# A change to a kernel

A Trainium2 kernel in Tile. Each change is traced through the code before it is run; then its result is given, and at the end why.

## The inputs

From the reference program:

~~~python
D_MODEL = 1024
BATCH = 1
SEQ = 512
DEPTH = 1
N_META = 16
D_SSD = D_MODEL
D_CONF = D_MODEL
D_MIX = D_SSD + D_CONF
SSD_HEADDIM = 64
SSD_HEADS = D_SSD // SSD_HEADDIM
SSD_GROUPS = 4
SSD_HPG = SSD_HEADS // SSD_GROUPS
SSD_STATE = 128
SSD_CONV = 4
SSD_CHUNK = 128
D_XBC = D_SSD + 2 * SSD_GROUPS * SSD_STATE
CONF_KERNEL = 31
D_IN = D_SSD + D_XBC + SSD_HEADS + 2 * D_CONF
PEER_HEADS = 8
PEER_NKEYS = 128
PEER_EXPERTS = PEER_NKEYS * PEER_NKEYS
PEER_DKEY = 256
PEER_TOPK = 16
PEER_BLOCK = 256
EPS = 1e-5
HEAD_DIM = 64
N_Q_HEADS = 8
N_KV_HEADS = 2
Q_REP = N_Q_HEADS // N_KV_HEADS
ATTN_WIDTH = N_Q_HEADS * HEAD_DIM
KV_WIDTH = N_KV_HEADS * HEAD_DIM
WINDOW = 128
ATTN_BLOCK = 128
N_GMLP_GROUPS = 8
GMLP_WIDTH = D_MODEL - ATTN_WIDTH
GMLP_GROUP_DIM = GMLP_WIDTH // N_GMLP_GROUPS
CHUNK = 128
MIX_WIDTH = ATTN_WIDTH + GMLP_WIDTH
IN_WIDTH = ATTN_WIDTH + 2 * KV_WIDTH + 2 * GMLP_WIDTH
N_EXPERTS = 32
TOP_K = 4
D_FF = D_MODEL
SWIGLU_LIMIT = 7.0
SWIGLU_ALPHA = 1.702
def setup_inputs(seed=0):
    out = dict(first_inputs(seed))
    for name, value in second_inputs(seed + 1).items():
        if name != "x":
            out[name + "_2"] = value
    return out
def setup_inputs(seed=0):
    import zlib
    import numpy as np
    out = dict(_drawn_inputs(seed))
    spreads = {}
    factors = {'ssd_conv_b': 2.778,
     'ssd_D': 10.657,
     'conf_conv_b': 3.146,
     'conf_ln_g': 2.779,
     'conf_ln_b': 5.152,
     'b_in_2': 3.62,
     'sinks_2': 49.815,
     'ln_v_g_2': 6.527,
     'ln_v_b_2': 24.121,
     'b_spatial_2': 4.153,
     'b_router_2': 4.347,
     'b_gate_2': 8.0,
     'b_up_2': 8.0,
     'b_down_2': 6.364,
     'ln2_b_2': 2.852,
     'ssd_norm_w': 2.751,
     'norm_ffn_w': 2.884,
     'b_out_2': 2.699}
    for name, (base, spread) in spreads.items():
        noise = np.random.default_rng([zlib.crc32(name.encode()), seed]).standard_normal(out[name].shape)
        drawn = base * np.exp(spread * noise) if base else spread * noise
        out[name] = __import__('jax').numpy.asarray(drawn.astype(out[name].dtype))
    for name, factor in factors.items():
        out[name] = (out[name] * factor).astype(out[name].dtype)
    return out
~~~

## The kernel

This version passes the check below. Parts that the changes do not touch are left out, as marked.

~~~python
from contextlib import ExitStack
import numpy as np
import concourse.bass as bass
import concourse.tile as tile
from concourse import mybir
F32 = mybir.dt.float32
F32R = mybir.dt.float32r
BF = mybir.dt.bfloat16
I32 = mybir.dt.int32
U32 = mybir.dt.uint32
AF = mybir.ActivationFunctionType
OP = mybir.AluOpType
# ... lines 13 to 30 left out
def layout(i):
# ... lines 32 to 37 left out
    for j in range(8):
        cols.append(np.arange(3088 + 128 * j, 3088 + 128 * (j + 1)))
        cols.append(np.arange(4112 + 128 * j, 4112 + 128 * (j + 1)))
    cols.append(np.arange(2048, 3072))
    cols.append(np.arange(1024, 2048))
# ... lines 43 to 69 left out
    for n in ("gate", "up", "down"):
# ... lines 71 to 83 left out
FUSE, GF = 104, 3.0
# ... lines 85 to 89 left out
class K:
# ... lines 91 to 94 left out
    def pool(self, st, name, bufs=1, space=None, side=None):
# ... lines 96 to 98 left out
        return st.enter_context(self.tc.tile_pool(name=name, bufs=bufs, **kw))
# ... lines 100 to 172 left out
    def phase_a(self):
# ... lines 174 to 177 left out
        mid = self.pool(st, "mid")
        xbc = mid.tile([128, 16, 528], F32, name="xbc")
        zt = mid.tile([128, 4, 1024], F32, name="zt")
        dts = mid.tile([128, 5, 16], F32, name="dts")
        dta = mid.tile([128, 5, 16], F32, name="dta")
        nacs, ea, dd, cd = (mid.tile([128, 5, 16], F32, name=q) for q in ("nacs", "ea", "dd", "cd"))
# ... lines 184 to 209 left out
        def wsplit(i):
            if i < 40:
                HL[i] = self.split(ip, W.pop(i), [128, 1024], "w", bufs=3, lo_eng=nc.gpsimd)
            elif i < 42:
                ks = slice(4 * (i - 40), 4 * (i - 39))
                w = W.pop(i).rearrange("p (k f) -> p k f", k=4)
# ... lines 216 to 277 left out
        def tap():
            while dve:
                g = dve.pop(0)
# ... lines 281 to 293 left out
        def offload(n):
            while n and pool:
                c = next(pool[0], None)
                if c is None:
                    pool.pop(0)
# ... lines 299 to 311 left out
        def chunk(i):
            hi, lo = HL.pop(i)
# ... lines 314 to 319 left out
        def conf(j, pa, pg):
# ... lines 321 to 338 left out
            def on_pool():
# ... lines 340 to 354 left out
                summed.append(j)
                yield 1
            dve.append(on_dve())
            pool.append(on_pool())
# ... lines 359 to 391 left out
        for n in range(2):
            pz = [self.bank("pz") for _ in range(4)]
            for kk in range(4):
# ... lines 395 to 398 left out
                hi, lo = HL.pop(i)
# ... lines 400 to 493 left out
        XT, BT, CB, XD, XW, LL, SS, Y = {}, {}, {}, {}, {}, {}, {}, {}
        def trans(c):
# ... lines 496 to 498 left out
            for q in (2, 0, 1):
                if q == 2 and c == 4:
                    continue
# ... lines 502 to 529 left out
        def state(c):
            n = SP5[c][2]
            Sn = SS[c + 1] = sp.tile([128, 1024], F32, name="S", bufs=2)
            S = SS.get(c)
            for g in range(2):
# ... lines 535 to 540 left out
                if S is None:
                    nc.vector.tensor_copy(Sn[:, gs], p)
                else:
                    nc.gpsimd.tensor_mul(v3(Sn)[:, 8 * g:8 * g + 8], v3(S)[:, 8 * g:8 * g + 8],
                                         bc(cd, c)[:, 8 * g:8 * g + 8])
                    nc.vector.tensor_add(Sn[:, gs], Sn[:, gs], p)
        def ymm(c, g):
            _, o, n = SP5[c]
            L = LL.pop((c, g))
# ... lines 550 to 600 left out
        at = [0]
# ... lines 602 to 608 left out
        def csteps(n):
            while at[0] < min(n, 28):
# ... lines 611 to 621 left out
                w = CF.pop(i)
# ... lines 623 to 868 left out
    def gather_tile(self, xn, t, idx, gate):
        nc, A = self.nc, self.A
        hs = self.h[:, t]
        seq = [("d", 0)]
        for hd in range(8):
            seq += [("d", hd + 1)] if hd < 7 else []
            seq += [("u", hd)]
        items = [(c, hd, k) for c, hd in seq for k in range(16)]
        act, bufs = {}, {}
        issued = 0
        for i, (c, hd, k) in enumerate(items):
# ... lines 880 to 886 left out
            u = bufs.pop(i)
            if c == "d":
                if k == 0:
                    act[hd] = self.a_pool.tile([128, 16], F32, name="act", bufs=4)
                nc.vector.scalar_tensor_tensor(u, u, 1.0, xn, op0=OP.mult, op1=OP.mult, accum_out=act[hd][:, k:k + 1])
# ... lines 892 to 898 left out
    def phase_b(self):
# ... lines 900 to 912 left out
        with ExitStack() as st:
# ... lines 914 to 925 left out
            seq = [A["w_q"][j] for j in range(16)] + [A["w_dT"][b] for b in range(FUSE)]
            ups = [A["w_up"][b * 128:(b + 1) * 128] for b in range(128)]
            for b in range(FUSE, 129):
                seq += [A["w_dT"][b]] if b < 128 else []
                seq += [ups[b - 1]] if b > FUSE else []
            seq += ups[:FUSE]
            at = [0]
            def wload(i):
                if i < len(seq):
                    W[i] = bp.tile([128, 1024], F32, name="wf", bufs=4)
                    nc.sync.dma_start(W[i], seq[i])
            def wsplit(i):
                if i < len(seq):
                    HL[i] = self.split(bp, W.pop(i), [128, 1024], "ws", bufs=3, lo_eng=nc.gpsimd)
            def weights():
# ... lines 941 to 944 left out
                return HL.pop(i)
# ... lines 946 to 952 left out
            with ExitStack() as s2:
# ... lines 954 to 963 left out
                xn = [xn0] + [qx.tile([128, 1024], F32, name="xn", bufs=2) for t in range(2)]
                def tsplit(t, q):
                    ts = slice(t * 128, (t + 1) * 128)
                    self.transpose_split(xh[:, :, ts], xl[:, :, ts], xn[t], (q,))
                def norm(t):
                    nc.vector.scalar_tensor_tensor(xn[t], h[:, t], ss[:, t:t + 1], fw, op0=OP.mult, op1=OP.mult)
# ... lines 970 to 978 left out
                def sumsq(t):
                    sq = xn[t] if t < 3 else qp.tile([128, 1024], F32, name="junk")
# ... lines 981 to 998 left out
                xn.append(qx.tile([128, 1024], F32, name="xn", bufs=2))
# ... lines 1000 to 1007 left out
                def first16(j):
# ... lines 1009 to 1011 left out
                    qT = QT.pop(j)
# ... lines 1013 to 1019 left out
                for j in range(16):
                    hi, lo = weights()
                    p = PQ.pop(j, None)
# ... lines 1023 to 1040 left out
            up = None
            v3 = lambda x: x.rearrange("p (b t) -> p b t", t=16)
            def load_g(j):
                GT[j] = up.tile([128, 24, 128], F32, name="G", bufs=2)
                nc.sync.dma_start(GT[j], self.gmap[:, :, j * 128:j * 128 + 128].rearrange("b p f -> p b f"))
            def load_s(j):
                if j < FUSE // 4:
                    S = up.tile([128, 2, 2, 384], F32, name="S", bufs=3)
                    for q in range(4):
                        ST[4 * j + q] = S[:, q // 2, q % 2]
                    nc.sync.dma_start(S.rearrange("p b c t -> p b (c t)"),
                                      self.smap[2 * j:2 * j + 2].rearrange("b p f -> p b f"))
            def ua(b):
                a = up.tile([128, 384], F32, name="ua", bufs=2)
                j = b % 8
                nc.vector.tensor_mul(v3(a), v3(ST.pop(b)), GT[b // 8][:, :, j * 16:(j + 1) * 16])
                return a
            def act(b):
                AA[b] = self.split(up, ua(b), [128, 384], "ua", bufs=3)
# ... lines 1060 to 1073 left out
            for b in range(FUSE):
# ... lines 1075 to 1079 left out
                if up is None and take(side, 3.3 if b < 12 else SR):
                    sr.close()
                    up = self.pool(sr, "up", side="right")
                if up is not None and FUSE // 8 not in GT and b > FUSE - 8:
# ... lines 1084 to 1119 left out
            junk = lambda: up.tile([128, 24, 128], F32, name="G", bufs=2).rearrange("p a b -> p (a b)")[:, :1024]
            rest = [(b, ua(b)) for b in (FUSE - 2, FUSE - 1)]
            for b, a in rest:
                AA[b] = self.split(up, a, [128, 384], "ua", bufs=3)
# ... lines 1124 to 1154 left out
    def cw_split(self, i, dst=None):
# ... lines 1156 to 1160 left out
        w = self.CW.pop(i)
# ... lines 1162 to 1184 left out
    def split(self, pool, src, shape, tag, bufs=2, hi_eng=None, lo_eng=None):
# ... lines 1186 to 1218 left out
    def phase_c(self):
# ... lines 1220 to 1230 left out
        WO = [tuple(wo[0].tile([128, 8, 512], F32R, name=n) for n in ("c_oh0", "c_ol0"))]
# ... lines 1232 to 1274 left out
        def qk(j):
# ... lines 1276 to 1278 left out
            hi, lo = HL.pop(i)
# ... lines 1280 to 1386 left out
        def attn_b(t):
            mh, ml = mix[t] = tuple(rp.tile([128, 8, 128], F32R, name=n, bufs=2) for n in ("c_mh", "c_ml"))
            sm = SM.pop(t)
# ... lines 1390 to 1401 left out
            def pv(i):
                j0, q = grp[i]
                pT = PT.pop(i)
# ... lines 1405 to 1427 left out
        def sgu_b(t):
            mh, ml = mix[t]
            sq = SG.pop(t)
# ... lines 1431 to 1448 left out
        def ln(t):
            r, s = R.pop(t)
            junk = rp.tile([128, 1024], BF, name="c_junk", bufs=1)
            self.ln_tail(rp, h[:, t], r, s, l1g, l1b, junk)
        def store(t):
# ... lines 1454 to 1475 left out
        WO.append(tuple(op.tile([128, 8, 512], F32R, name=n) for n in ("c_oh1", "c_ol1")))
# ... lines 1477 to 1482 left out
        attn_s(2)
        attn_b(0)
        sgu_b(0)
        attn_e(2)
        load_row(l1g, "l1g")
        load_row(l1b, "l1b")
        for k in range(4):
            wout(1, k)
        outp(0, 0)
        attn_b(1)
        sgu_b(1)
        attn_n(2)
        for k in range(4, 8):
            wout(1, k)
        outp(1, 0)
        attn_s(3)
        attn_e(3)
        outp(0, 1)
        ln(0)
        sgu_a(2)
        attn_n(3)
        attn_b(2)
        outp(1, 1)
        store(0)
        sgu_b(2)
        ln(1)
        RT = [self.route(rp, t) for t in range(4)]
        go = lambda t: next(RT[t], None)
        go(0)
        sgu_a(3)
        store(1)
        outp(2, 0)
        go(0)
        attn_b(3)
        go(1)
        sgu_b(3)
        outp(2, 1)
        go(0)
        ln(2)
        go(1)
        outp(3, 0)
        go(1)
        go(2)
        outp(3, 1)
        go(2)
        s6.close()
        s1.close()
        self.open_weights()
        store(2)
        ln(3)
        go(2)
        go(3)
        store(3)
        self.wsplit()
        go(3)
        self.wsplit()
        go(3)
        st.close()
    def early_x(self, t):
        nc = self.nc
        m = self.em[t]
        nc.vector.tensor_scalar(m, self.io128r, self.rank[:, t, 0:1], self.oh[:, t, 0:1], op0=OP.is_equal, op1=OP.mult)
        if t < 2:
            return
        if t == 2:
            self.px = [self.bank("px0"), self.bank("px1")]
        for q in range(0 if t == 2 else 3, t + 1):
            for k in range(8):
                nc.tensor.matmul(self.px[k // 4][:, k % 4 * 128:k % 4 * 128 + 128], self.h[:, q, k * 128:(k + 1) * 128],
                                 self.em[q], start=(q == 0 and k % 4 == 0), stop=(q == 3 and k % 4 == 3))
    def open_weights(self):
        self.wst = ExitStack()
        self.wfp = self.pool(self.wst, "mwf")
        self.wsp = self.pool(self.wst, "mws")
        self.wring = [self.wfp.tile([128, 2, 1024], F32, name=f"m_wf{i}") for i in range(10)]
        big, small = list(range(2, NBIG)), list(range(NBIG, 32))
        self.order = [0, 1]
        while big or small:
            self.order += [q.pop(0) for q in (small, big) if q]
        n = len(self.order)
# ... lines 1563 to 1569 stand in the diff
        self.wfree, self.wq, self.wahead = list(self.wring), [], 0
        self.wnext()
    def pos_of(self, i):
# ... lines 1573 to 1578 stand in the diff
        t = self.wring.pop(0)
        self.wring.append(t)
        return t
    def wnext(self):
        while self.wseq and self.wfree:
            m, i, q = self.wseq.pop(0)
            w = self.wfree.pop(0)
            src = self.A["e_" + m]
            e = self.pos_of(i)
            if e < D0:
                src = src[e, q].rearrange("k p f -> p k f")
            else:
                if e not in self.perm:
                    self.perm[e] = self.nc.values_load(self.ptab[0:1, e:e + 1], engines=[mybir.EngineType.SP],
                                                       min_val=0, max_val=31)
                src = src[bass.ds(self.perm[e], 1), q].rearrange("o k p f -> p (o k) f")
            self.nc.sync.dma_start(w, src)
            self.wq.append([w, self.is_big(i), q % 2 or m == "gate", None, self.is_wide(i)])
    def wsplit(self):
        nc = self.nc
        e = next((e for e in self.wq if e[1] and e[3] is None), None)
        if e is None or self.wahead == WAHEAD:
            return
        w = e[0]
        wh = self.wsp.tile([128, 2, 1024], F32R, name="m_wh", bufs=WAHEAD)
        wl = self.wsp.tile([128, 2, 1024], F32R, name="m_wl", bufs=WAHEAD)
        for k2 in range(2):
            nc.scalar.copy(wh[:, k2], w[:, k2])
            eng = nc.gpsimd if e[2] and k2 else nc.vector
            eng.tensor_tensor(wl[:, k2], w[:, k2], wh[:, k2], op=OP.subtract)
        e[3] = (wh, wl, w)
        self.wahead += 1
        if not e[4]:
            self.wfree.append(w)
            self.wnext()
    def wtake(self):
        return self.wq.pop(0)
    def wdone(self, e):
        if e[1]:
            self.wahead -= 1
        if not e[1] or e[4]:
            self.wfree.append(e[0])
            self.wnext()
        self.wsplit()
    def route_init(self, st):
        nc = self.nc
        c = self.rtp = self.pool(st, "rtp")
        self.io128r = c.tile([128, 128], F32, name="io128r")
        nc.gpsimd.iota(self.io128r, pattern=[[1, 128]], base=0, channel_multiplier=0,
                       allow_small_or_imprecise_dtypes=True)
        self.negc = c.tile([128, 128], BF, name="negc")
        self.rt = c.tile([128, 8, 32], F32, name="rt")
        nc.sync.dma_start(self.rt, self.A["w_rt"].rearrange("p (k e) -> p k e", e=32))
        self.io32 = c.tile([128, 32], F32, name="io32")
        nc.gpsimd.iota(self.io32, pattern=[[1, 32]], base=0, channel_multiplier=0, allow_small_or_imprecise_dtypes=True)
        self.tok = c.tile([128, 4], I32, name="tok")
        nc.gpsimd.iota(self.tok, pattern=[[128, 4]], base=0, channel_multiplier=1)
        self.oh = c.tile([128, 4, 32], F32, name="oh_e")
        self.gates = c.tile([128, 4, 4], F32, name="gates")
        self.dest = c.tile([128, 4, 4], I32, name="dest")
        self.place = c.tile([128, 4, 4], F32, name="place")
        self.gov = c.tile([128, 4, 4], F32, name="gov")
        self.rank = c.tile([128, 4, 32], F32, name="rank")
        self.ohk = c.tile([128, 4, 4, 32], F32, name="ohk")
        self.rows = c.tile([128, 32], I32, name="rows")
        self.scat, self.man = [], None
        self.io512 = c.tile([128, 32], F32, name="io512")
        nc.gpsimd.iota(self.io512, pattern=[[512, 32]], base=0, channel_multiplier=0, allow_small_or_imprecise_dtypes=True)
        self.em = [c.tile([128, 128], F32, name=f"em{t}") for t in range(4)]
        self.nblk = c.tile([1, 66], I32, name="nblk")
        self.ptab = c.tile([1, 32], I32, name="ptab")
        self.pos = c.tile([128, 32], F32, name="pos")
        self.cnt = c.tile([128, 32], F32, name="cnt")
        self.tokf = c.tile([128, 1], F32, name="tokf")
        nc.vector.tensor_copy(self.tokf, self.tok[:, 0:1])
    def zero_init(self, b):
        nc = self.nc
        if b == 0:
            nc.gpsimd.dma_start(self.rowtab[:16384].rearrange("(p f) o -> p (f o)", p=128), self.zero.bitcast(I32))
            nc.gpsimd.dma_start(self.rowtab[16384:], self.zero[:, :1].bitcast(I32))
    def route(self, cp, t):
        nc = self.nc
        hT = []
        for q in range(2):
            pt = self.bank("pt")
            hT.append(cp.tile([128, 4, 128], F32, name="r_hT", bufs=2))
# ... lines 1665 to 1691 left out
        slot = cp.tile([128, 32], F32, name="r_slot", bufs=2)
# ... lines 1693 to 1701 left out
        for k in range(4):
# ... lines 1703 to 1707 left out
            self.scat.append(i)
# ... lines 1709 to 1757 left out
        scr = mp.tile([128, 1024], F32, name="m_y", bufs=2)
# ... lines 1759 to 1771 left out
        scr2 = mp.tile([128, 1024], F32, name="m_y", bufs=2)
        I = scr2.rearrange("p (e f) -> p e f", f=32)[:1]
# ... lines 1774 to 1779 left out
        nc.vector.tensor_tensor(U, U, I, op=OP.mult)
# ... lines 1781 to 1784 left out
        nc.vector.tensor_reduce(V, I, axis=AX.X, op=OP.add)
# ... lines 1786 to 1842 left out
    def spread_y(self, c, y, stop=True):
        ps = []
        r = y.shape[0]
        for n in range(2):
            ps.append(self.bank("pc"))
# ... lines 1848 to 1896 left out
    def phase_d(self, out):
        nc, A, h, tc = self.nc, self.A, self.h, self.tc
        with ExitStack() as st:
# ... lines 1900 to 1904 left out
            bias = {"gate": bgu[:, :512], "up": bgu[:, 512:], "down": bdn}
# ... lines 1906 to 1911 left out
            S = {}
            N = len(self.order)
            def bload(*ms):
                bf = mp.tile([128, 1024], F32, name="m_y", bufs=2)
# ... lines 1916 to 1930 left out
            def split_x(xg):
                x = xb.pop(0)
# ... lines 1933 to 1938 left out
            def small_x(xg):
                x = xsm.pop(0)
# ... lines 1941 to 1945 left out
            def small_h(hid):
                x = xsm.pop(0)
# ... lines 1948 to 1953 left out
            def free(x):
                (xb if isinstance(x, tuple) else xsm).append(x)
            def fetch(i):
                if i < N:
                    pos = self.order[i]
                    if self.is_big(i):
                        S["xg"] = gather(self.rows[:, pos:pos + 1])
                    else:
                        S["xg"] = gather(self.rows[:64, pos:pos + 1], 64)
            def xnext(i):
                if i < N:
                    S["xn"] = (split_x if self.is_big(i) else small_x)(S["xg"])
                    if self.is_wide(i) or not self.is_big(i):
                        pick(i)
                    if self.is_wide(i):
                        S["xg"] = gather(S["oidx"][:64], 64)
                    else:
                        fetch(i + 1)
            def xwide(i):
                if i < N and self.is_wide(i):
                    S["xw"] = small_x(S["xg"])
# ... lines 1975 to 1989 left out
            def gemm(x, m, i, mid, xw=None):
                pos, big = self.pos_of(i), self.is_big(i)
                ps = [fb.pop(0) for _ in range(2 if big else 1)]
                pw = fb.pop(0) if xw is not None else None
                for q in range(4):
# ... lines 1995 to 2002 left out
                    for f in mid.get(q, ()):
                        f()
                    if (i or m == "down") and m != "gate":
                        next(later, None)
                if big:
                    for n in range(2):
                        r = slice(64 * n, 64 * n + 64)
                        nc.tensor.matmul(ps[n], selr[r, pos:pos + 1].to_broadcast([64, 128]), bias[m][r],
                                         start=False, stop=True)
                else:
                    small_bias(ps[0], m, pos)
                if pw is not None:
                    small_bias(pw, m, pos)
                    return ps, pw
                return ps
            def hidden(pg, pu, big):
                def run():
                    hid = S["hid"] = mp.tile([128, 1024], F32, name="m_hid", bufs=1)
                    for n in range(2 if big else 1):
                        self.act_fn(mp, hid[:, n * 512:(n + 1) * 512], pg[n], pu[n])
                    fb.extend([*pg, *pu])
                return run
            def hid_t(big):
                return lambda: S.__setitem__("ht", (split_x if big else small_h)(S["hid"]))
            def evict(ps, big):
                y = mp.tile([128, 1024], F32, name="m_y", bufs=2)
                for n in range(2):
                    if big:
                        nc.scalar.copy(y[:, n * 512:(n + 1) * 512], ps[n])
                    else:
                        nc.scalar.copy(y[:64, HN[n][1]], ps[0][HN[n][0]])
                fb.extend(ps)
                return y
            def extra():
                at = nc.values_load(self.nblk[0:1, 65:66], engines=[mybir.EngineType.SP], min_val=0, max_val=16256)
                idx = S["oidx"] = mp.tile([128, 1], I32, name="o_idx")
                nc.sync.dma_start(idx, self.rowtab[bass.ds(at, 128)])
            def rest():
                yield from self.dispatch(mp)
                yield
                for t in range(4):
                    nc.gpsimd.tensor_scalar(h[:, t], h[:, t], ALPHA, None, op0=OP.mult)
                    yield
                    yield from self.spread(self.em[t], cm, t)
                    yield
            later = rest()
            for q in (0, 64):
                nc.vector.tensor_add(self.zero[q:q + 64, 32:64], self.ident[q:q + 64, q:q + 32],
                                     self.ident[q:q + 64, q + 32:q + 64])
            nc.vector.memset(sels[0], 0.0)
            nc.vector.memset(blk, 0.0)
            for q in (0, 64):
                nc.vector.memset(blk[q:q + 64, q:q + 64], 1.0)
            nc.vector.memset(sels[1], 0.0)
            x = xb.pop(0)
            for q in range(2):
                p4 = self.px[q].rearrange("p (j f) -> p j f", f=128)
                ks = slice(4 * q, 4 * q + 4)
                nc.scalar.copy(x[0][:, ks], p4)
                nc.vector.tensor_sub(x[1][:, ks], p4, x[0][:, ks])
            banks = [self.bank("pd") for _ in range(8)]
            fb, tb = banks[:6], banks[6:]
            def bank(name):
                tb.append(tb.pop(0))
                return tb[-1]
            self.bank = bank
            cm = self.rt[:, :4].rearrange("p k e -> p (k e)")
            bg = bload("gate", "up")
            pend = []
            def store():
                while pend:
                    dst, y = pend.pop(0)
                    nc.sync.dma_start(dst, y)
            self.rank_experts(mp, selr, *sels)
            ht = None
            for i in range(N):
                big = self.is_big(i)
                if i == 0:
                    mid = {0: [lambda: S.__setitem__("rt", self.load_rows(mp)), extra],
                           2: [lambda: bprep(bgu, bg)],
                           3: [lambda: self.rows_tail(S["rt"], sels[0]), lambda: fetch(1)]}
                elif self.is_wide(i - 1):
                    S["act"]()
# ... lines 2086 to 2093 stand in the diff
                    if wide:
                        S["act"], S["actw"] = hidden(G[0], U[0], True), hidden([G[1]], [U[1]], False)
                        free(xw)
# ... lines 2097 to 2102 stand in the diff
                    before = self.is_big(i - 1)
                    if i == N - 1:
                        mid = {0: [S["act"]], 2: [lambda: S.__setitem__("hn", small_h(S["hid"]))]}
                    else:
                        mid = {1: [lambda: xnext(i + 1)], 3: [lambda: xwide(i + 1)]}
                    ht = S["ht"]
                    pos = self.order[i - 1]
                    if self.is_wide(i - 1):
                        D, Dw = gemm(ht, "down", i - 1, mid, S["hw"])
                        free(S["hw"])
                    else:
                        D = gemm(ht, "down", i - 1, mid)
                    free(ht)
                    S["y"] = evict(D, before)
                    n, r = (128, 128 * pos) if before else (64, 64 * (pos + NBIG))
                    pend.append((self.ybuf[r:r + n], S["y"][:n]))
# ... lines 2119 to 2124 stand in the diff
                    else:
                        mid = {0: [store]}
                    up(mid)
                    x = S["xn"]
            store()
            for t in range(4):
                for k in range(4):
                    if k % 2 == 0:
                        w = self.wfree.pop(0) if self.wfree else self.wsp.tile([128, 2, 1024], F32R, name="m_wh", bufs=WAHEAD).bitcast(F32)
                    yg.append(w[:, k % 2])
                    nc.gpsimd.indirect_dma_start(
                        out=w[:, k % 2], out_offset=None, in_=self.ybuf,
                        in_offset=bass.IndirectOffsetOnAxis(ap=self.dest[:, t, k:k + 1], axis=0))
            l2b = self.row(mp, "l2b", "m_y", bufs=2)
            l2g = self.row(mp, "l2g", "m_hid", bufs=1)
            dg = mp.tile([128, 6, 128], F32, name="m_xg", bufs=1)
            for i, (t, k) in enumerate(PK):
                nc.vector.tensor_scalar(dg[:, i], self.ident, self.gates[:, t, k:k + 1], None, op0=OP.mult)
            D = gemm(S["hn"], "down", N - 1, {})
            y = evict(D, False)[:64]
            tb[:] = [b for b in banks if b not in D] + list(D)
            s = self.rt[:, 4, :8].rearrange("p (t n) -> p t n", n=2)
            O = [self.wfree.pop(0) for _ in range(2)]
            def total(t):
                for k in range(4):
                    if (t, k) in PK:
                        continue
                    nc.vector.scalar_tensor_tensor(h[:, t], yg[4 * t + k], self.gates[:, t, k:k + 1], h[:, t],
                                                   op0=OP.mult, op1=OP.add)
                    yield
                parts = [(dg[:, i], yg[4 * t + k]) for i, (a, k) in enumerate(PK) if a == t]
                yield from self.combine(PC[t], parts, t, s[:, t])
            stat = lambda t: self.last_stat(t, s[:, t], O[t // 2][:, t % 2])
            fin = lambda t: self.last_out(out, t, O[t // 2][:, t % 2], l2g, l2b)
            def both(big, small):
                for i, _ in enumerate(big):
                    for _ in range(6 if i else 1):
                        next(small, None)
                for _ in small:
                    pass
            PC = [self.spread_y(self.em[t], y, t == 0) for t in range(4)]
            both(total(0), iter(()))
            for t in range(1, 4):
                both(total(t), stat(t - 1))
                fin(t - 1)
            self.last_tile(out, 3, s[:, 3], O[1][:, 1], yg[4], l2g, l2b)
            self.man.close()
            self.overflow(mp, xb, gather, mm, s, out)
        self.wst.close()
    def overflow(self, mp, xs, gather, mm, s, out):
        nc, A, tc = self.nc, self.A, self.tc
        ds = bass.ds
        n = nc.values_load(self.nblk[0:1, 0:1], min_val=0, max_val=32)
        with tc.For_i(0, n, 1) as i:
            e = nc.values_load(self.nblk[0:1, ds(i + 1, 1)], min_val=0, max_val=31)
            at = nc.values_load(self.nblk[0:1, ds(i + 33, 1)], min_val=0, max_val=16383)
            idx = mp.tile([128, 1], I32, name="o_idx")
            nc.sync.dma_start(idx, self.rowtab[ds(at, 128)])
            x = xs[0]
            self.transpose_split(*x, gather(idx))
            def biased(m, x):
                b = mp.tile([128, 1024], F32, name="m_y", bufs=2)
                nc.sync.dma_start(b, A["b_" + m][ds(e, 1)].to_broadcast([128, 1024]))
                ps = [self.bank("pm0"), self.bank("pm1")]
                for q in range(4):
                    w = self.wtile()
                    nc.sync.dma_start(w, A["e_" + m][ds(e, 1), q].rearrange("o k p f -> p (o k) f"))
                    wh = self.wsp.tile([128, 2, 1024], F32R, name="m_wh", bufs=WAHEAD)
                    wl = self.wsp.tile([128, 2, 1024], F32R, name="m_wl", bufs=WAHEAD)
                    for k2 in range(2):
                        nc.scalar.copy(wh[:, k2], w[:, k2])
                        nc.vector.tensor_sub(wl[:, k2], w[:, k2], wh[:, k2])
                    mm(ps, x, wh, wl, q, True)
                for n in range(2):
                    ns = slice(n * 512, (n + 1) * 512)
                    nc.vector.tensor_add(b[:, ns], ps[n], b[:, ns])
                return b
            g = biased("gate", x)
            u = biased("up", x)
            hid = mp.tile([128, 1024], F32, name="m_hid", bufs=1)
# ... lines 2205 to 2234 left out
def kernel(**inputs):
# ... lines 2236 to 2239 left out
    A = {n: nc.dram_tensor(f"in_{n}_dram", a.shape, mybir.dt.from_np(a.dtype), kind="ExternalInput").ap()
# ... lines 2241 to 2246 left out
~~~

## The check

Each version is built for the chip and then run in the instruction-level simulator with its race detector on. The run must end, and the outputs must be finite and agree with the reference within bounds. A version can fail by a data race, a semaphore race, a deadlock, NaN or inf, wrong values, a read of memory that it has not written, or a refusal by the build. The simulator fills memory that was never written with NaN and refuses most reads of bytes that still belong to an earlier tile. Tile gives a tile its slot at its first write; tiles of one tag take their slots in the order in which the code first writes them, while other ready work may be reordered; a deadlock over slots is found when the kernel is built.

## Change 1, to the kernel above

~~~diff
--- before.py
+++ after.py
@@ -1563,7 +1563,7 @@
         seq = []
         for i in range(n):
             g, u, d = [("gate", i)], [("up", i)], [("down", i - 1)] if i else []
-            seq += g + u + d if i == n - 1 else g + d + u
+            seq += g + u + d if self.late(i) else g + d + u
         seq.append(("down", n - 1))
         self.wseq = [(m, i, q) for m, i in seq for q in range(4)]
         self.perm = {}
@@ -1573,6 +1573,8 @@
         return self.order[i]
     def is_big(self, i):
         return self.order[i] < NBIG
+    def late(self, i):
+        return i > 1 and not self.is_big(i)
     def is_wide(self, i):
         return self.order[i] == 2
     def wtile(self):
@@ -2086,8 +2088,12 @@
                     mid = {0: [hid_t(True), S["actw"]], 2: [lambda: S.__setitem__("hw", small_h(S["hid"]))]}
                 else:
                     mid = {0: [S["act"]], 2: [hid_t(self.is_big(i - 1))]}
+                upmid = [store]
+                if self.late(i) and i < N - 1:
+                    upmid.append(mid.pop(2)[0])
                 wide = self.is_wide(i)
                 xw = S["xw"] if wide else None
+                mid.setdefault(1, []).append(store)
                 G = gemm(x, "gate", i, mid, xw)
                 def up(mid):
                     U = gemm(x, "up", i, mid, xw)
@@ -2097,6 +2103,9 @@
                     else:
                         S["act"] = hidden(G, U, big)
                     free(x)
+                late_up = self.late(i) and i < N - 1
+                if late_up:
+                    up({0: upmid})
                 if i == N - 1:
                     up({0: [store]})
                 if i:
@@ -2119,6 +2128,9 @@
                     if self.is_wide(i - 1):
                         pend.append((self.ybuf[YEND - 64:], evict([Dw], False)[:64]))
                 if i < N - 1:
+                    if late_up:
+                        x = S["xn"]
+                        continue
                     if i == 0:
                         mid = {0: [lambda: S.__setitem__("bd", bload("down"))], 2: [lambda: xnext(1)],
                                3: [lambda: bprep(bdn, S["bd"])]}
~~~

### Trace

1. The diff, hunk by hunk.
 - Weight sequence: `seq += g + u + d if self.late(i) else g + d + u` alters the order of the loads that fill `wring` and `wq`.
 - `late(i)`: true for `i > 1` and small.
 - Gate set-up: `upmid = [store]`; for late `i < N - 1` the key 2 callback moves out of `mid`; `store` is appended under key 1 of every gate.
 - After `def up`: late iterations run `up({0: upmid})` before down. It touches `fb` banks, `xb`/`xsm`, tag `m_hid`.
 - Tail: late iterations set `x = S["xn"]` and `continue`, skipping the old `up` and its `store` of `m_y` tiles.

2. Iteration kinds. `self.order = [0, 1]`, then small and big alternate, small first. So i=0,1 are big, i=2 is pos NBIG (small, late), i=3 is pos 2 (big, wide), i=4 is small and late with a wide predecessor. The end uses `small_h(S["hid"])` and `evict(D, False)`, so N-1 is small, hence late.

3. Does the weight queue agree with the gemm order? Entries come by `self.wq.pop(0)`, so any disagreement multiplies wrong weights.
 - i=0: g0 u0. i=1: g1 d0 u1, and the code runs gate, down, up.
 - i=2: g2 u2 d1; the code runs gate, `up({0: upmid})`, down(1).
 - i=3: g3 d2 u3; not late, gate, down, up.
 - i=4: g4 u4 d3; the code matches.
 - N-1: late gives g u d; `if i == N - 1: up({0: [store]})` precedes down. Then `("down", n - 1)` last, as `D = gemm(S["hn"], ...)` takes it.
 Each gemm has four `q`, each seq entry four. The orders agree on every trip.

4. Can a big entry reach the head of `wq` unsplit, now that eight small entries stand together? The ring has 10 tiles. With g2 and u2 (8 small) holding 8 tiles, two tiles remain for d1. `wsplit` on a non-wide big entry does `self.wfree.append(w)` and `self.wnext()`, so those tiles recycle. Each of the eight `wdone` calls ends in `self.wsplit()`, so d1's first quarter is split well before it is taken. For d3 (wide, tile held until done), the window of 10 at the start of g4 holds g4, u4 and d3's first two; again several `wdone` calls follow before d3. Entries for i=0 and 1 are unchanged, so the loads issued by `open_weights` before `rank_experts` stay the same positions. It holds.

5. Callback for late trips. `mid.pop(2)[0]`: for i=2 `mid` is `{0: [S["act"]], 2: [hid_t(...)]}`; for i=4 it is the wide form `{0: [hid_t(True), S["actw"]], 2: [... "hw" ...]}`. Both have key 2 with one function. i=N-1 is excluded by `i < N - 1` and keeps it in gate. i=0 is not late, so its own key 2 (`bprep`) stays. No KeyError.

6. Does `S["ht"]` or `S["hw"]` exist before down reads it? Late i: up's q=0 runs `upmid`, setting `ht` (or `hw` at i=4), then `ht = S["ht"]` is read afterwards, and `gemm(ht, "down", i - 1, mid, S["hw"])` too. At i=4 `ht` itself comes at gate q=0. In order.

7. Is `m_hid` (bufs=1) overwritten early, since its read moves from gate q=2 to up q=0? `hid(i-1)` is written by `S["act"]` at gate q=0; the next `hidden` run is gate of i+1. `up` only builds a closure with `S["act"] = hidden(G, U, big)`. At i=4 `act` runs first, `hid_t(True)` reads, then `actw` takes the second tile, read by `small_h` in up. The `next(later, None)` calls come after `f()` in the same q, and gate makes none, so `later` work is not interposed between write and read. No slot cycle appears.

8. Banks: `fb` has 6.
 - i=2: G1,U1 hold 4; gate takes 1 (5); act returns 4; up 1 (2); down(1) 2 (4); evict returns 2.
 - i=3: holds 2, gate 3 (5), act returns 2 (3), down 1 (4, back to 3), up 3 (6). Exactly full, never beyond.
 - i=4: `S["act"]()` before gate returns 4 (2); gate 1 (3); `actw` returns 2 (1); up 1 (2); down wide 3 (5); both evicts return them.
 - Small tail: 2 held, gate 3, act 1, up 2, down 3.
 No pop of an empty list. The transposes use `tb`, apart from `fb`.

9. Operand buffers. Before, x(i), ht(i-1) and xn(i+1) were held together. Now `free(x)` in `up` comes before `xnext(i + 1)` in down, so the peak is no greater. At i=4 x(4) and `hw` are small together, as before. Reuse of a freed x is an ordinary tile dependency, and Tile orders write after read.

10. Are `y` stores lost or late? After down(i-1) on a late trip, `pend` gets one pair (two at i=4) and `continue` skips the old up. The next gate runs `store` at q=1, by the key 1 append. Between evict and that point only gate q=0 runs: `act` (tag `m_hid`) and no `later`. `m_y` has 2 slots; the two of i=4 are stored in gate 5 before down(4) evicts. After N-2 the gate of N-1 stores; after N-1's down, the `store()` behind the loop precedes the gathers from `ybuf`. On i=0 `pend` is empty.

11. Small bias and selection. `pick(i+1)`, called only if expert i+1 is wide or small, runs inside `xnext(i + 1)` in down(i-1). Formerly up(i)'s `small_bias` came after that pick, now it comes before. Down(i)'s bias still follows `pick(i+2)` exactly as earlier. `pick` is left out, but no moved bias faces more later picks than before.

12. Loop variables: `x = S["xn"]` on the `continue` path is set in down's q=1 by `xnext(i + 1)`, since the `i == N - 1` branch is not taken. `xwide(3)` runs in down(1)'s q=3 at i=2, so i=3 finds `S["xw"]`. `up` uses `G`, `wide`, `xw`, `x`, all bound before the early call.

13. Weighing. No new operand, engine or dtype appears; only emission order moves. PE order also follows: the Trainium skill's TensorE page says matmuls start and complete in program order, and each gemm keeps its own banks from `fb`. The riskiest change is the deferred `y` store, closed by `mid.setdefault(1, []).append(store)` and the final `store()`; next is the weight order, closed by step 3. The forecast is that the check passes, with the left-out `pick`, `small_bias` and `dispatch` the residual doubt.

Verdict before the run: it passes the check (chance of passing: 88 in 100).

### Result

The version passed the check. It also gave the right result on a Trainium2 chip.

## Why change 1 passed

A near version deadlocked:

~~~text
DeadlockException: Deadlock detected!
Tile m_y_20535 (needed by I-20536, InstTensorCopy from kernel.py::2035) is waiting for a slot of tag 'm_y' (without tag= or offset=, a tile's tag is its name) of pool 'mp' (bufs=2); all of that tag's slots are held by m_y_20402, m_y_20405.
If the tiles on a line above must be live at the same time, raise bufs= for their tag or give some of them another tag.
  line 2254, in kernel: with tile.TileContext(nc) as tc:
~~~

From that version to this one:

~~~diff
--- before.py
+++ after.py
@@ -2094,4 +2094,5 @@
                 wide = self.is_wide(i)
                 xw = S["xw"] if wide else None
+                mid.setdefault(1, []).append(store)
                 G = gemm(x, "gate", i, mid, xw)
                 def up(mid):
~~~

On a late trip `continue` skips the old second half, so the eviction of down(i-1) is no longer followed at once by `up(mid)` with `mid = {0: [store]}`. `m_y` has 2 slots, and a tile gives its slot up only after the store that reads it.

The tight place is the trip after the wide expert. Trip 4 is small and late: its `upmid` store comes before down(3). Down(3) is wide, so `S["y"] = evict(D, before)` and `evict([Dw], False)` fill both slots and leave two pairs in `pend`. On trip 5 `mid.setdefault(1, []).append(store)` empties `pend` in the gate, before down(4) evicts.

The near version lacks only that line. There down(4) needs a third `m_y` while both earlier stores are written after it. The message says so: a third `m_y` waits, two are held, `bufs=2`. Counted through the near source, the instruction it blames is the small branch of `evict`, `nc.scalar.copy(y[:64, HN[n][1]], ps[0][HN[n][0]])`, which fits the small down(4). The trip is likely, since the message does not name it; the exact loop that holds back the later store is not printed either. Other late trips that a big trip follows leave one tile, so the next eviction takes the second slot and the store follows in `up`.

The trace in hindsight. The forecast was right. Step 10 decided it: "the two of i=4 are stored in gate 5 before down(4) evicts", which is exactly what the near version lacked. The bank counts of step 8 recount the same: 2 held, then 5, 3, 4, 3 and 6 on trip 3, and 2, 3, 1, 2, 5 on trip 4. Step 3's queue order also recounts. Steps 4 and 11 leaned on left-out lines (the value of `WAHEAD`, the body of `gemm` around the takes, `pick`), and step 13 kept `dispatch` as a doubt. The pass settles these for the simulator, and the correct chip run for the run made.

To carry over. When a reordered loop postpones the stores that release a small tile tag, count the tiles evicted between two stores on the trip that evicts most, here the wide one with two, and check that a store is written before the next eviction exceeds `bufs`.
